# A change to a kernel

A Trainium2 kernel in Tile for eight cores. Each change is traced through the code before it is run; then its result is given, and at the end why.

## The inputs

From the reference program:

~~~python
D_MODEL = 1024
BATCH = 1
SEQ = 1024
DEPTH = 1
N_ATT_HEADS = 4
ATT_DK = 64
ATT_DV = 2 * ATT_DK
ATT_QK_W = N_ATT_HEADS * 2 * ATT_DK
ATT_V_W = N_ATT_HEADS * ATT_DV
Q_BLOCK = 128
CHUNK = 128
SGU_GROUPS = 4
SGU_GROUP_DIM = 128
SGU_W = SGU_GROUPS * SGU_GROUP_DIM
IN_W = 2 * ATT_QK_W + ATT_V_W + 2 * SGU_W
BRANCH_W = ATT_V_W + SGU_W
N_EXPERTS = 16
CAP_FACTOR = 2
D_FF_EXPERT = 2048
EPS = 1e-6
kernel_name = "hybrid_diffattn_sgu_ec_moe_encoder"
_drawn_inputs = setup_float32
def setup_float32(seed: int = 0) -> dict:
    key = jax.random.key(0)
    ks = jax.random.split(key, 24)
    f32 = jnp.float32
    L, D = DEPTH, D_MODEL
    nrm = lambda k, shape, scale: jax.random.normal(k, shape, f32) * scale
    return {
        "x": jax.random.normal(ks[0], (BATCH, SEQ, D), f32),
        "norm_mix_g": 1.0 + nrm(ks[1], (L, D), 0.02),
        "w_in": nrm(ks[2], (L, D, IN_W), D ** -0.5),
        "w_gate": nrm(ks[3], (L, D, 2 * D), D ** -0.5),
        "b_gate": nrm(ks[4], (L, 2 * D), 0.02),
        "lam_q1": nrm(ks[5], (L, ATT_DK), 0.1),
        "lam_k1": nrm(ks[6], (L, ATT_DK), 0.1),
        "lam_q2": nrm(ks[7], (L, ATT_DK), 0.1),
        "lam_k2": nrm(ks[8], (L, ATT_DK), 0.1),
        "subln_g": 1.0 + nrm(ks[9], (L, ATT_DV), 0.02),
        "sgu_ln_g": 1.0 + nrm(ks[10], (L, SGU_W), 0.02),
        "sgu_ln_b": nrm(ks[11], (L, SGU_W), 0.02),
        "sgu_w": nrm(ks[12], (L, SGU_GROUPS, CHUNK, CHUNK), CHUNK ** -0.5),
        "sgu_b": 1.0 + nrm(ks[13], (L, SGU_GROUPS, CHUNK), 0.02),
        "w_branch": nrm(ks[14], (L, BRANCH_W, D), (BRANCH_W // 2) ** -0.5),
        "w_out": nrm(ks[15], (L, D, D), D ** -0.5),
        "norm_ffn_g": 1.0 + nrm(ks[16], (L, D), 0.02),
        "w_router": nrm(ks[17], (L, D, N_EXPERTS), D ** -0.5),
        "w_e_gate": nrm(ks[18], (L, N_EXPERTS, D, D_FF_EXPERT), D ** -0.5),
        "w_e_up": nrm(ks[19], (L, N_EXPERTS, D, D_FF_EXPERT), D ** -0.5),
        "w_e_down": nrm(ks[20], (L, N_EXPERTS, D_FF_EXPERT, D), D_FF_EXPERT ** -0.5),
        "final_norm_g": 1.0 + nrm(ks[21], (D,), 0.02),
    }
def setup_float32(seed=0):
    import zlib
    import numpy as np
    out = dict(_drawn_inputs(seed))
    spreads = {}
    factors = {'b_gate': 8.0,
     'lam_q1': 8.0,
     'lam_k2': 3.091,
     'subln_g': 5.011,
     'sgu_ln_g': 6.726,
     'sgu_ln_b': 7.367,
     'sgu_b': 7.644,
     'norm_ffn_g': 4.49,
     'final_norm_g': 2.749}
    for name, (base, spread) in spreads.items():
        noise = np.random.default_rng([zlib.crc32(name.encode()), seed]).standard_normal(out[name].shape)
        drawn = base * np.exp(spread * noise) if base else spread * noise
        out[name] = __import__('jax').numpy.asarray(drawn.astype(out[name].dtype))
    for name, factor in factors.items():
        out[name] = (out[name] * factor).astype(out[name].dtype)
    return out
def setup_inputs():
    return {k: jnp.asarray(v).astype(jnp.bfloat16) for k, v in setup_float32(0).items()}
~~~

## The kernel

This version passes the check below.

~~~python
import numpy as np
import concourse.bass as bass
import concourse.tile as tile
from concourse import mybir
from concourse import libnrt
BF = mybir.dt.bfloat16
F16 = mybir.dt.float16
F32 = mybir.dt.float32
I32 = mybir.dt.int32
ACT = mybir.ActivationFunctionType
ALU = mybir.AluOpType
AX = mybir.AxisListType
G8 = [list(range(8))]
EPS = 1e-6
ALL = ("core_a", "core_b", "hbm")
def input_shard_spec():
    return {
        "x": (None, ALL, None),
        "w_e_gate": (None, ALL, None, None),
        "w_e_up": (None, ALL, None, None),
        "w_e_down": (None, ALL, None, None),
        "final_norm_g": (ALL,),
    }
def core_tables():
    pos = np.arange(1024, dtype=np.float32)
    r = np.arange(128, dtype=np.float32)
    aug = np.zeros((8, 3, 5, 1024), np.float16)
    bd = np.zeros((8, 128, 128), np.float16)
    for c in range(8):
        s = 2.0 ** (-2.0 * (c // 2 + 1))
        aug[c, 1, 0:2], aug[c, 2, 0:2] = -s * pos, 1.0
        aug[c, 0, 2:5] = 1.0
        aug[c, 1, 2], aug[c, 2, 2] = 1.0, s * pos
        aug[c, 1, 3], aug[c, 2, 3] = -1.0, -s * pos
        bd[c] = -s * np.abs(r[:, None] - r[None, :])
    return aug, bd
def sync_dep(tc, later, earlier):
    tc.add_manual_dep(
        later.ins, earlier.ins.name,
        mybir.DependencyInfo(mybir.DependencyClass.Sync, mybir.DependencyReason.DATA),
        reason="pace",
    )
def kernel(tc, ins, outs):
    nc = tc.nc
    out = outs[0]
    V, S, P, T = nc.vector, nc.scalar, nc.gpsimd, nc.tensor
    aug_np, bd_np = core_tables()
    augd = nc.inline_tensor(aug_np, name="augtab")
    bdd = nc.inline_tensor(bd_np, name="bdtab")
    cst = np.zeros((128, 256), np.float16)
    cst[:, 0:128] = np.eye(128)
    cst[:, 128:256] = np.arange(128)[None, :]
    cstd = nc.inline_tensor(cst, name="csttab")
    colt = np.zeros((128, 8, 2), np.float16)
    colt[:, :, 0] = np.arange(128)[:, None]
    colt[:, :, 1] = 128 * np.arange(8)[None, :]
    coltd = nc.inline_tensor(colt, name="colttab")
    kixd = nc.inline_tensor((1023 - np.arange(1024, dtype=np.int32)).reshape(8, 128, 1), name="kixtab")
    selt = np.zeros((6, 2, 128), np.float16)
    selt[0:3, 0], selt[3:6, 1] = 1.0, 1.0
    seld = nc.inline_tensor(selt, name="seltab")
    RING = 22
    ctx = []
    def pool(**kw):
        p = tc.tile_pool(**kw)
        ctx.append(p)
        return p.__enter__()
    cp = pool(name="const", bufs=1)
    wp = pool(name="wring", bufs=RING)
    sp = pool(name="scratch", bufs=1)
    ps_cm = tc.tile_pool(name="psum", bufs=1, space=bass.MemoryType.PSUM)
    psum = [ps_cm.__enter__()]
    def bank(shape, dt=F32, name="bk", tag="sm"):
        n = {"sm": 1, "av": 1, "s2": 2, "s1": 2, "big": 2}[tag]
        return psum[0].tile(shape, dt, name=name, tag=tag, bufs=n)
    rot = ["sm", "av", "s2", "s2"]
    rotc = [0]
    def sm(shape, dt=F32, name="smt", tag=None):
        if tag is None:
            tag = rot[rotc[0] % len(rot)]
            rotc[0] += 1
        return bank(shape, dt, name, tag)
    def big(shape, dt=F32, name="bigt"):
        return bank(shape, dt, name, "big")
    loads = []
    hold = {}
    def wload(src, shape):
        t = wp.tile([128, 2048], BF, name="wchunk", tag="w")
        a, b = shape
        v = t[:].rearrange("p (a b) -> p a b", a=a)
        i = nc.sync.dma_start(out=v, in_=src)
        lag = 2 if len(loads) < 8 else 3
        if len(loads) >= lag:
            sync_dep(tc, i, loads[-lag])
        if len(loads) in hold:
            sync_dep(tc, i, hold[len(loads)])
        loads.append(i)
        return v
    ms = tc.manual_schedule()
    ms.__enter__()
    S.preload_act_table_set("natural_log_exp_and_others")
    xt = cp.tile([128, 1024], BF, name="xt")
    nc.sync.dma_start(out=xt[:], in_=ins["x"][0])
    cf = cp.tile([128, 256], F16, name="cf")
    S.dma_start(out=cf[:], in_=cstd[:, 0:256])
    vec = cp.tile([8, 128], BF, name="vec")
    S.dma_start(out=vec[:], in_=ins["norm_mix_g"].rearrange("o (k p) -> (o k) p", p=128))
    vecb = cp.tile([25, 128], BF, name="vecb")
    wz = cp.tile([128, 512], BF, name="wz")
    V.memset(wz[:], 0.0)
    epsc = cp.tile([128, 1], F32, name="epsc")
    V.memset(epsc[:], EPS)
    pid = nc.gpsimd.partition_id()
    id16 = cf[:, 0:128]
    iota128 = cf[:, 128:256]
    win = ins["w_in"][0]
    def colchunk(w, c0):
        return wload(w[:, c0:c0 + 256].rearrange("(k p) f -> p k f", p=128), (8, 256))
    wq = [colchunk(win, 256 * i) for i in range(4)]
    dp_cm = tc.tile_pool(name="dense", bufs=1)
    dp = dp_cm.__enter__()
    aug = dp.tile([128, 5, 1024], F16, name="aug")
    V.memset(aug[64:128, :, :], 0.0)
    vaug = dp.tile([128, 8, 132], F16, name="vaug")
    V.memset(vaug[:, :, 128:132], 1.0)
    qa1, qa2, kL, kR, kD = (aug[:, i, :] for i in range(5))
    bdiag = dp.tile([128, 128], F16, name="bdiag")
    P.dma_start(out=aug[64:67, :, :], in_=augd[bass.ds(pid, 1)].rearrange("o r v f -> (o r) v f"))
    P.dma_start(out=bdiag[:], in_=bdd[bass.ds(pid, 1)].rearrange("o p f -> (o p) f"))
    def late_loads():
        lamv = dp.tile([128, 4, 64], BF, name="lamv")
        for i, n in enumerate(["lam_q1", "lam_k1", "lam_q2", "lam_k2"]):
            nc.sync.dma_start(out=lamv[:, i, :], in_=ins[n][0, :].partition_broadcast(128))
        wr = cp.tile([128, 8, 16], BF, name="wr")
        nc.sync.dma_start(out=wr[:], in_=ins["w_router"][0].rearrange("(k p) e -> p k e", p=128))
        sel = cp.tile([6, 2, 128], F16, name="sel")
        nc.sync.dma_start(out=sel[:], in_=seld[:, :, :])
        colb0 = cp.tile([128, 8, 2], F16, name="colb0")
        nc.sync.dma_start(out=colb0[:], in_=coltd[:, :, :])
        return lamv, wr, sel, colb0
    wus = [colchunk(win, 1536 + 256 * i) for i in range(4)]
    wq += [colchunk(win, 1024 + 256 * i) for i in range(2)]
    slg = dp.tile([128, 512], BF, name="slg")
    slb = dp.tile([128, 512], BF, name="slb")
    sbb = dp.tile([128, 512], BF, name="sbb")
    sw = dp.tile([128, 4, 128], BF, name="sw")
    nc.sync.dma_start(out=slg[:], in_=ins["sgu_ln_g"][0, :].partition_broadcast(128))
    nc.sync.dma_start(out=slb[:], in_=ins["sgu_ln_b"][0, :].partition_broadcast(128))
    nc.sync.dma_start(out=sw[:], in_=ins["sgu_w"][0].rearrange("g t s -> t g s"))
    nc.sync.dma_start(out=sbb[:], in_=ins["sgu_b"][0].rearrange("g t -> (g t)").partition_broadcast(128))
    P.dma_start(out=vecb[0:16, :], in_=ins["b_gate"].rearrange("o (k p) -> (o k) p", p=128))
    P.dma_start(out=vecb[16:24, :], in_=ins["norm_ffn_g"].rearrange("o (k p) -> (o k) p", p=128))
    kix = cp.tile([128, 1], I32, name="kix")
    P.dma_start(out=kix[:], in_=kixd[bass.ds(pid, 1)].rearrange("o p f -> (o p) f"))
    P.dma_start(out=vecb[24:25, :], in_=ins["subln_g"][:, :])
    wg = [colchunk(ins["w_gate"][0], 256 * i) for i in range(8)]
    lamv, wr, sel, colb0 = late_loads()
    wb = [colchunk(ins["w_branch"][0], 256 * i) for i in range(4)]
    wo = []
    for h in range(2):
        for c in range(2):
            wo.append(wload(ins["w_out"][0][512 * c:512 * c + 512, 512 * h:512 * h + 512].rearrange("(k p) f -> p k f", p=128), (4, 512)))
    iota1k = cp.tile([128, 1024], F16, name="iota1k")
    gfb = cp.tile([128, 1024], BF, name="gfb")
    nc.sync.dma_start(out=gfb[:], in_=ins["norm_ffn_g"][0, :].partition_broadcast(128))
    glb = cp.tile([128, 128], BF, name="glb")
    nc.sync.dma_start(out=glb[:], in_=ins["final_norm_g"][:].partition_broadcast(128))
    def expert_loads(e):
        g, u, d = [], [], []
        for j in range(8):
            g.append(colchunk(ins["w_e_gate"][0, e], 256 * j))
            u.append(colchunk(ins["w_e_up"][0, e], 256 * j))
        for h in range(2):
            for j in range(4):
                d.append(wload(ins["w_e_down"][0, e][512 * j:512 * j + 512, 512 * h:512 * h + 512].rearrange("(k p) f -> p k f", p=128), (4, 512)))
        return g, u, d
    idb = cp.tile([128, 128], BF, name="idb")
    V.tensor_copy(idb[:], id16)
    idf = cp.tile([128, 128], F32, name="idf")
    V.tensor_copy(idf[:], id16)
    junk = cp.tile([128, 1024], F32, name="junk")
    ss = cp.tile([128, 1], F32, name="ss")
    S.activation(junk[:], xt[:], ACT.Square, accum_out=ss[:])
    rstd = cp.tile([128, 1], F32, name="rstd")
    def rsqrt_act(dst, src, n):
        S.activation(dst, src, ACT.Ln, bias=epsc[:], scale=1.0 / n)
        S.activation(dst, dst, ACT.Exp, scale=-0.5)
    rsqrt_act(rstd[:], ss[:], 1024.0)
    def rsqrt(dst, src, n):
        m = list(dst.shape)
        y, xh, t = (sp.tile(m, F32, name="rq%d" % i, tag="rq%d" % i, bufs=2) for i in range(3))
        V.tensor_scalar(xh[:], src, 1.0 / n, EPS, ALU.mult, ALU.add)
        V.tensor_scalar(y[:].bitcast(I32), xh[:].bitcast(I32), 1, None, ALU.arith_shift_right)
        V.tensor_scalar(y[:].bitcast(I32), y[:].bitcast(I32), -1, 0x5F3759DF, ALU.mult, ALU.add)
        V.tensor_scalar(xh[:], xh[:], -0.5, None, ALU.mult)
        for it in range(2):
            if m[1] == 1:
                V.scalar_tensor_tensor(t[:], y[:], xh[:], y[:], ALU.mult, ALU.mult)
            else:
                V.tensor_tensor(t[:], y[:], y[:], ALU.mult)
                V.tensor_tensor(t[:], t[:], xh[:], ALU.mult)
            V.scalar_tensor_tensor(dst if it == 1 else y[:], t[:], 1.5, y[:], ALU.add, ALU.mult)
    def warm(n, tag="s1"):
        wt = bank([128, 512], F32, "wt", tag)
        for _ in range(n):
            T.matmul(wt[:], wz[:, 0:128], wz[:], start=True, stop=True)
    warm(7)
    vcol = cp.tile([128, 33], F32, name="vcol")
    vps = sm([128, 8], BF, name="vps", tag="av")
    T.transpose(vps[:], vec[:], idb[0:8, 0:8])
    V.tensor_copy(vcol[:, 0:8], vps[:])
    hT = dp.tile([128, 8, 128], F16, name="hT")
    for h in range(2):
        xps = sm([128, 4, 128], BF, name="xps", tag="s2")
        for k in range(4):
            T.transpose(xps[:, k, :], xt[:, 512 * h + 128 * k:512 * h + 128 * k + 128], idb[:])
        V.tensor_tensor(hT[:, 4 * h:4 * h + 4, :], xps[:], vcol[:, 4 * h:4 * h + 4].unsqueeze(2).broadcast_to([128, 4, 128]), ALU.mult)
    RB = dp.tile([128, 128], F32, name="RB")
    def projT(w2, tag=None):
        pt = sm([128, 4, 128], name="projT", tag=tag)
        for c in range(4):
            for k in range(8):
                T.matmul(pt[:, c, :], w2[c // 2][:, k, 128 * (c % 2):128 * (c % 2) + 128], hT[:, k, :], start=k == 0, stop=k == 7)
        return pt
    def projN_half(pt, w2, c):
        for k in range(8):
            T.matmul(pt[:, 256 * c:256 * c + 256], hT[:, k, :], w2[c][:, k, :], start=k == 0, stop=k == 7)
    def projN(w2):
        pt = sm([128, 512], name="projN")
        for c in range(2):
            projN_half(pt, w2, c)
        return pt
    qs = dp.tile([64, 8, 128], F16, name="qs")
    ks = dp.tile([64, 8, 128], F16, name="ks")
    vs = dp.tile([128, 8, 128], F16, name="vs")
    pq = projT(wq[0:2], "sm")
    rbp = bank([128, 128], F32, "rbp", "s1")
    T.matmul(rbp[:], rstd[:].broadcast_to([128, 128]), idf[:], start=True, stop=True)
    S.activation(RB[:], rbp[:], ACT.Copy)
    pk = projT(wq[2:4], "av")
    for dst, pt, sc in ((qs, pq, 0.125), (ks, pk, 1.0)):
        for c in range(2):
            rb = RB[64 * c:64 * c + 64, :].unsqueeze(1).broadcast_to([64, 4, 128])
            V.scalar_tensor_tensor(dst[:, c::2, :], pt[64 * c:64 * c + 64], sc, rb, ALU.mult, ALU.mult)
    with tc.collective(replica_groups=G8, shared_outs=[qa1[0:64, :], kL[0:64, :]], sems=1) as cc:
        (r,) = cc.sems
        n = cc.remote_dma_broadcast_einops(qa1[0:64, :].rearrange("p (r f) -> p r f", r=8), qs[:], remote_sem=r, rearrange="R p S f -> S p R f")
        n += cc.remote_dma_broadcast_einops(kL[0:64, :].rearrange("p (r f) -> p r f", r=8), ks[:], remote_sem=r, rearrange="R p S f -> S p R f")
        cc.wait_inc(r, n, acquire=[qa1[0:64, :], kL[0:64, :]])
    pu = projT(wus[0:2])
    uT = dp.tile([128, 512], F32, name="uT")
    uz = dp.tile([128, 4, 128], F32, name="uz")
    V.tensor_tensor(uz[:], pu[:], RB[:].unsqueeze(1).broadcast_to([128, 4, 128]), ALU.mult)
    S.activation(uT[:], uz[:].rearrange("p c t -> p (c t)"), ACT.Gelu)
    pss = sm([128, 512], name="projN")
    projN_half(pss, wus[2:4], 0)
    sguT = dp.tile([128, 4, 128], F16, name="sguT")
    def v_stage():
        pv = projN(wq[4:6])
        S.activation(vs[:, 0::2, :], pv[:].rearrange("p (h f) -> p h f", h=4), ACT.Copy, scale=rstd[:])
        V.tensor_copy(vs[:, 1::2, :], vs[:, 0::2, :])
        with tc.collective(replica_groups=G8, shared_outs=[vaug[:, :, 0:128]], sems=1) as cc:
            (r,) = cc.sems
            n = cc.remote_dma_broadcast_einops(vaug[:, :, 0:128], vs[:], remote_sem=r, rearrange="R p S f -> S p R f")
            cc.wait_inc(r, n, acquire=[vaug[:, :, 0:128]])
    snt = dp.tile([128, 512], F16, name="sn")
    swT = dp.tile([128, 4, 128], BF, name="swT")
    st6 = dp.tile([128, 6], F32, name="st6")
    mv = dp.tile([128, 2], F32, name="mv")
    srs = dp.tile([128, 1], F32, name="srs")
    def sgu_a():
        V.bn_stats(st6[:], sg[:])
        V.bn_aggr(mv[:], st6[:])
        yield
        y, xh, t = (dp.tile([128, 1], F32, name="sq%d" % i) for i in range(3))
        V.tensor_scalar(xh[:], mv[:, 1:2], EPS, None, ALU.add)
        V.tensor_scalar(y[:].bitcast(I32), xh[:].bitcast(I32), 1, None, ALU.arith_shift_right)
        yield
        V.tensor_scalar(y[:].bitcast(I32), y[:].bitcast(I32), -1, 0x5F3759DF, ALU.mult, ALU.add)
        V.tensor_scalar(xh[:], xh[:], -0.5, None, ALU.mult)
        yield
        for it in range(2):
            V.scalar_tensor_tensor(t[:], y[:], xh[:], y[:], ALU.mult, ALU.mult)
            yield
            V.scalar_tensor_tensor(srs[:] if it else y[:], t[:], 1.5, y[:], ALU.add, ALU.mult)
            yield
        V.tensor_scalar(sg[:], sg[:], mv[:, 0:1], srs[:], ALU.subtract, ALU.mult)
        yield
        V.tensor_tensor(sg[:], sg[:], slg[:], ALU.mult)
        yield
        V.tensor_tensor(snt[:], sg[:], slb[:], ALU.add)
        while True:
            yield
    def sgu_b():
        swp = sm([128, 4, 128], BF, name="swp", tag="sm")
        for g in range(4):
            T.transpose(swp[:, g, :], sw[:, g, :], idb[:])
        S.activation(swT[:], swp[:], ACT.Copy)
    def sgu_c():
        zps = sm([128, 4, 128], name="zps", tag="sm")
        for g in range(4):
            T.matmul(zps[:, g, :], snt[:, 128 * g:128 * g + 128], swT[:, g, :], start=True, stop=True)
        zb = dp.tile([128, 512], F32, name="zb")
        V.tensor_tensor(zb[:], zps[:].rearrange("p g t -> p (g t)"), sbb[:], ALU.add)
        V.tensor_tensor(sguT[:].rearrange("p g t -> p (g t)"), zb[:], uT[:], ALU.mult)
    tg = dp.tile([128, 16, 128], F32, name="tg")
    def gate_pe(gi, tag="sm", pg=None):
        if pg is None:
            pg = projT(wg[2 * gi:2 * gi + 2], tag=tag)
        gz = dp.tile([128, 4, 128], F32, name="gz", tag="gz", bufs=2)
        V.tensor_tensor(gz[:], pg[:], RB[:].unsqueeze(1).broadcast_to([128, 4, 128]), ALU.mult)
        return gi, gz
    def gate_act(gp, cs=range(4)):
        gi, gz = gp
        for c in cs:
            m = 4 * gi + c
            S.activation(tg[:, m, :], gz[:, c, :], ACT.Tanh, bias=bgh[:, m:m + 1], scale=0.5)
    V.tensor_copy(qa2[0:64, :], qa1[0:64, :])
    V.tensor_copy(kD[0:64, :], kL[0:64, :])
    V.tensor_copy(kR[0:64, :], kL[0:64, :])
    oall = dp.tile([128, 8, 128], F16, name="oall")
    negm = dp.tile([128, 8], F16, name="negm")
    rden = dp.tile([128, 8], F32, name="rden")
    s1t, s2t, pTt = {}, {}, {}
    def att_a(j):
        s1 = s1t[j] = bank([128, 1024], F32, "s1", "s1")
        a, b = 128 * j, 128 * j + 128
        for c0 in (0, 512):
            lo, hi = c0, min(c0 + 512, a)
            if lo < hi:
                T.matmul(s1[:, lo:hi], qa1[:, a:b], kL[:, lo:hi], start=True, stop=True)
            lo, hi = max(c0, b), c0 + 512
            if lo < hi:
                T.matmul(s1[:, lo:hi], qa1[:, a:b], kR[:, lo:hi], start=True, stop=True)
            if c0 <= a < c0 + 512:
                T.matmul(s1[:, a:b], qa1[:, a:b], kD[:, a:b], start=True, stop=False)
                T.matmul(s1[:, a:b], id16, bdiag[:], start=False, stop=True)
        V.tensor_reduce(negm[:, j:j + 1], s1[:], axis=AX.X, op=ALU.max, negate=True)
    def att_m(j):
        s2t[j] = sm([128, 4, 128], name="s2", tag="s2")
        mr = s2t[j][64:65, 0, :]
        T.matmul(mr, negm[:, j:j + 1], id16, start=True, stop=True)
        S.activation(qa2[64:65, 128 * j:128 * j + 128], mr, ACT.Copy)
    def att_b(j):
        a, b = 128 * j, 128 * j + 128
        pT = pTt[j] = dp.tile([128, 8, 128], F16, name="pT", tag="pT", bufs=4)
        for h in range(2):
            s2 = s2t[j] if h == 0 else sm([128, 4, 128], name="s2", tag="s2")
            for kt in range(4 * h, 4 * h + 4):
                kk = slice(128 * kt, 128 * kt + 128)
                kv = kL if kt < j else (kR if kt > j else kD)
                T.matmul(s2[:, kt % 4, :], kv[:, kk], qa2[:, a:b], start=True, stop=kt != j)
                if kt == j:
                    T.matmul(s2[:, kt % 4, :], id16, bdiag[:], start=False, stop=True)
            S.activation(pT[:, 4 * h:4 * h + 4, :], s2[:], ACT.Exp)
    def att_c(j, tag="av"):
        av = sm([128, 132], name="avt", tag=tag)
        for kt in range(8):
            T.matmul(av[:, 0:129], pTt[j][:, kt, :], vaug[:, kt, 0:129], start=kt == 0, stop=kt == 7)
        V.reciprocal(rden[:, j:j + 1], av[:, 128:129])
        V.tensor_scalar(oall[:, j, :], av[:, 0:128], rden[:, j:j + 1], None, ALU.mult)
    bgh = cp.tile([128, 16], F32, name="bgh")
    subg = cp.tile([128, 1], F32, name="subg")
    def vecb_cols():
        vpb = sm([128, 26], BF, name="vpb", tag="sm")
        T.transpose(vpb[:, 0:25], vecb[:], idb[0:25, 0:25])
        V.tensor_copy(vcol[:, 8:33], vpb[:, 0:25])
        V.tensor_scalar(bgh[:], vcol[:, 8:24], 0.5, None, ALU.mult)
        V.tensor_scalar(subg[:], vcol[:, 32:33], 1.0 - 0.2, None, ALU.mult)
    nlam = dp.tile([128, 1], F32, name="nlam")
    wrf = cp.tile([128, 8, 16], F32, name="wrf")
    gq = []
    def lam_a():
        lj = dp.tile([128, 2, 64], F32, name="lj")
        V.tensor_tensor(lj[:], lamv[:, 0::2, :], lamv[:, 1::2, :], ALU.mult)
        l2 = dp.tile([128, 2], F32, name="l2")
        V.tensor_reduce(l2[:], lj[:], axis=AX.X, op=ALU.add)
        le = dp.tile([128, 2], F32, name="le")
        S.activation(le[:], l2[:], ACT.Exp)
        return le
    def gate_fill(gi):
        g = gate_pe(gi)
        gq.extend([(g, (0, 1)), (g, (2, 3))])
    fill = {1: [sgu_b], 2: [vecb_cols], 3: [lambda: gate_fill(0)], 6: [sgu_c]}
    LAG = 3
    sgen = sgu_a()
    att_a(0)
    projN_half(pss, wus[2:4], 1)
    sg = dp.tile([128, 512], F32, name="sg")
    S.activation(sg[:], pss[:], ACT.Gelu, scale=rstd[:])
    S.preload_act_table_set("exp_and_others")
    next(sgen)
    att_a(1)
    next(sgen)
    cq = {3: [0], 4: [1, 2], 5: [3], 6: [4], 7: [5, 6, 7]}
    for j in range(8):
        att_m(j)
        if j < 6:
            att_a(j + 2)
            next(sgen)
        att_b(j)
        if j == 0:
            v_stage()
        if gq:
            gate_act(*gq.pop(0))
        for c in cq.get(j, []):
            att_c(c, "sm" if c == 6 else "av")
            next(sgen)
        for f in fill.get(j, []):
            f()
    le = lam_a()
    V.scalar_tensor_tensor(nlam[:], le[:, 1:2], -0.2, le[:, 0:1], ALU.add, ALU.subtract)
    V.tensor_tensor(wrf[:], wr[:], vcol[:, 24:32].unsqueeze(2).broadcast_to([128, 8, 16]), ALU.mult)
    orecv = dp.tile([128, 8, 128], F16, name="orecv")
    with tc.collective(replica_groups=G8, shared_outs=[orecv[:]], sems=1) as cc:
        (r,) = cc.sems
        n = cc.remote_dma_broadcast_einops(orecv[:], oall[:], remote_sem=r, rearrange="R p S f -> S p R f")
        cc.wait_inc(r, n, acquire=[orecv[:]])
    gate_act(gate_pe(1, "s2"))
    gate_act(gate_pe(2, "s2"))
    pg3 = projT(wg[6:8], tag="s2")
    msg = dp.tile([128, 8, 128], F32, name="msg")
    pysg = []
    for h in range(2):
        py = sm([128, 4, 128], name="py", tag=("sm", "av")[h])
        for c in range(4):
            w = wb[2 * h + c // 2]
            for k in range(4):
                T.matmul(py[:, c, :], w[:, 4 + k, 128 * (c % 2):128 * (c % 2) + 128], sguT[:, k, :], start=k == 0, stop=k == 3)
        pysg.append(py)
    at = dp.tile([128, 4, 128], F32, name="at")
    V.scalar_tensor_tensor(at[:], orecv[:, 1::2, :], nlam[:], orecv[:, 0::2, :], ALU.mult, ALU.add)
    ass = dp.tile([128, 4], F32, name="ass")
    asj = dp.tile([128, 2, 128], F32, name="asj")
    for h in range(4):
        V.scalar_tensor_tensor(asj[:, 1, :], at[:, h, :], 1.0, at[:, h, :], ALU.mult, ALU.mult, accum_out=ass[:, h:h + 1])
    rsqrt(ass[:], ass[:], 128.0)
    at16 = dp.tile([128, 4, 128], F16, name="at16")
    V.tensor_tensor(at16[:], at[:], ass[:].unsqueeze(2).broadcast_to([128, 4, 128]), ALU.mult)
    gate_act(gate_pe(3, pg=pg3))
    atp = sm([128, 4, 128], F16, name="atp", tag="s2")
    for h in range(4):
        T.transpose(atp[:, h, :], at16[:, h, :], id16)
    attT = dp.tile([128, 4, 128], F16, name="attT")
    V.tensor_scalar(attT[:], atp[:], subg[:], None, ALU.mult)
    for h in range(2):
        V.scalar_tensor_tensor(msg[:, 4 * h:4 * h + 4, :], tg[:, 8 + 4 * h:12 + 4 * h, :], 1.0, pysg[h][:], ALU.add, ALU.mult)
    mixT = dp.tile([128, 8, 128], F16, name="mixT")
    pys = []
    for h in range(2):
        py = sm([128, 4, 128], name="py", tag="s2")
        for c in range(4):
            w = wb[2 * h + c // 2]
            for k in range(4):
                T.matmul(py[:, c, :], w[:, k, 128 * (c % 2):128 * (c % 2) + 128], attT[:, k, :], start=k == 0, stop=k == 3)
        ya = dp.tile([128, 4, 128], F32, name="ya", tag="ya", bufs=2)
        V.scalar_tensor_tensor(ya[:], tg[:, 4 * h:4 * h + 4, :], 1.0, py[:], ALU.add, ALU.mult)
        V.tensor_tensor(mixT[:, 4 * h:4 * h + 4, :], ya[:], msg[:, 4 * h:4 * h + 4, :], ALU.add)
    x2 = cp.tile([128, 1024], F32, name="x2")
    ssq = dp.tile([128, 2], F32, name="ssq")
    x2T = dp.tile([128, 8, 128], F32, name="x2T")
    x2g = dp.tile([128, 1024], F32, name="x2g")
    h2b = cp.tile([128, 1024], BF, name="h2b")
    pos = [sm([128, 512], name="po", tag="s2"), sm([128, 512], name="po", tag="sm")]
    for kk in range(2):
        for h in range(2):
            for k in range(4 * kk, 4 * kk + 4):
                T.matmul(pos[h][:], mixT[:, k, :], wo[2 * h + kk][:, k % 4, :], start=k == 0, stop=k == 7)
    for h in range(2):
        hs = slice(512 * h, 512 * h + 512)
        V.scalar_tensor_tensor(x2[:, hs], pos[h][:], 0.5, xt[:, hs], ALU.mult, ALU.add)
        P.tensor_tensor(x2g[:, hs], x2[:, hs], gfb[:, hs], ALU.mult)
    lp = sm([128, 16], name="lp", tag="av")
    for h in range(2):
        hs = slice(512 * h, 512 * h + 512)
        S.activation(junk[:, hs], x2[:, hs], ACT.Square, accum_out=ssq[:, h:h + 1])
        xp = sm([128, 4, 128], name="xp", tag="s2")
        for k in range(4):
            T.transpose(xp[:, k, :], x2[:, 512 * h + 128 * k:512 * h + 128 * k + 128], idf[:])
        if h == 0:
            S.activation(x2T[:, 0:4, :], xp[:], ACT.Copy)
        else:
            V.tensor_copy(x2T[:, 4:8, :], xp[:])
    for k in range(8):
        T.matmul(lp[:], x2T[:, k, :], wrf[:, k, :], start=k == 0, stop=k == 7)
    warm(6)
    rs2 = cp.tile([128, 1], F32, name="rs2")
    V.tensor_tensor(rs2[:], ssq[:, 0:1], ssq[:, 1:2], ALU.add)
    rsqrt(rs2[:], rs2[:], 1024.0)
    nmx = dp.tile([128, 1], F32, name="nmx")
    V.tensor_reduce(nmx[:], lp[:], axis=AX.X, op=ALU.max, negate=True)
    V.tensor_tensor(nmx[:], nmx[:], rs2[:], ALU.mult)
    ex = dp.tile([128, 16], F32, name="ex")
    exs = dp.tile([128, 1], F32, name="exs")
    S.activation(ex[:], lp[:], ACT.Exp, bias=nmx[:], scale=rs2[:], accum_out=exs[:])
    rex = dp.tile([128, 1], F32, name="rex")
    V.reciprocal(rex[:], exs[:])
    aff = cp.tile([128, 16, 2], F32, name="aff")
    V.tensor_scalar(aff[:, :, 0], ex[:], rex[:], 1e-30, ALU.mult, ALU.max)
    ai = aff[:].bitcast(I32)
    V.scalar_tensor_tensor(ai[:, :, 1], ai[:, :, 0], -1024, kix[:].broadcast_to([128, 16]), ALU.bitwise_and, ALU.bitwise_or)
    pcs = dp.tile([128, 16, 3], BF, name="pcs")
    res = dp.tile([128, 16], F32, name="res")
    V.tensor_copy(pcs[:, :, 0], aff[:, :, 1])
    V.tensor_tensor(res[:], aff[:, :, 1], pcs[:, :, 0], ALU.subtract)
    V.tensor_copy(pcs[:, :, 1], res[:])
    V.tensor_tensor(pcs[:, :, 2], res[:], pcs[:, :, 1], ALU.subtract)
    apT = sm([48, 128], BF, name="apT", tag="sm")
    T.transpose(apT[:], pcs[:].rearrange("p e f -> p (e f)"), idb[:])
    warm(4)
    affT = cp.tile([48, 128], BF, name="affT")
    hold[37] = V.tensor_copy(affT[:], apT[:])
    S.activation(h2b[:], x2g[:], ACT.Copy, scale=rs2[:])
    affc = cp.tile([128, 8, 2, 2], F32, name="affc")
    affr = cp.tile([6, 8, 128], BF, name="affr")
    dp_cm.__exit__(None, None, None)
    ps_cm.__exit__(None, None, None)
    ps2_cm = tc.tile_pool(name="psum2", bufs=1, space=bass.MemoryType.PSUM, reuse_waits="tile")
    psum[0] = ps2_cm.__enter__()
    fp_cm = tc.tile_pool(name="ffn", bufs=1, reuse_waits="tile")
    fp = fp_cm.__enter__()
    h2all = fp.tile([128, 2, 8, 512], BF, name="h2all", tag="hx")
    x2r = fp.tile([128, 8, 128], F32, name="x2r")
    with tc.collective(replica_groups=G8, shared_outs=[affc[:], affr[:], h2all[:], x2r[:]], sems=4) as cc:
        r0, r1, r2, r3 = cc.sems
        n0 = cc.remote_dma_broadcast_einops(affr[:], affT[:], remote_sem=r0, rearrange="R (S e) t -> S e R t")
        n0 += cc.remote_dma_broadcast_einops(affc[:], aff[:].rearrange("p (s e) f -> p s e f", s=8), remote_sem=r0, rearrange="R p S e f -> S p R e f")
        n1 = cc.remote_dma_broadcast_einops(h2all[:, 0], h2b[:, 0:512], remote_sem=r1, repeat="R p f -> S p R f")
        n3 = cc.remote_dma_broadcast_einops(h2all[:, 1], h2b[:, 512:1024], remote_sem=r3, repeat="R p f -> S p R f")
        n2 = cc.remote_dma_broadcast_einops(x2r[:], x2[:].rearrange("p (s f) -> p s f", s=8), remote_sem=r2, rearrange="R p S f -> S p R f")
        cc.wait_inc(r0, n0, acquire=[affc[:], affr[:]])
        cc.wait_inc(r1, n1, acquire=[h2all[:, 0]])
        cc.wait_inc(r3, n3, acquire=[h2all[:, 1]])
        cc.wait_inc(r2, n2, acquire=[x2r[:]])
    for j in range(8):
        P.tensor_scalar(iota1k[:, 128 * j:128 * j + 128], iota128, float(128 * j), None, ALU.add)
    idx = cp.tile([128, 2], F32, name="idx")
    gval = cp.tile([128, 2], F32, name="gval")
    NA = 4
    st = {}
    def rank_pe(e):
        for bn in ("bp", "bd"):
          bp = st[e, bn] = big([128, 1024], name=bn)
          for h in range(2):
            T.matmul(bp[:, 512 * h:512 * h + 512], sel[:, e, :], affr[:].rearrange("p r t -> p (r t)")[:, 512 * h:512 * h + 512], start=True, stop=True)
    def rank_act(e):
        bp = st[e, "bp"]
        ca = st[e, "ca"] = fp.tile([128, NA + 1], F32, name="ca", tag="ca", bufs=2)
        cj = fp.tile([128, 1024], BF, name="cj", tag="cj")
        for j in range(NA):
            S.activation(cj[:], bp[:], ACT.Sign, bias=affc[:, j, e, 1:2], scale=-1.0, accum_out=ca[:, j:j + 1])
        S.activation(cj[:, 0:512], bp[:, 0:512], ACT.Sign, bias=affc[:, NA, e, 1:2], scale=-1.0, accum_out=ca[:, NA:NA + 1])
    def rank_cnt(e):
        bp, ca = st[e, "bd"], st[e, "ca"]
        cd = fp.tile([128, 8 - NA], F32, name="cd", tag="cd", bufs=2)
        dj = fp.tile([128, 1024], BF, name="dj", tag="dj")
        for j in range(NA, 8):
            c = 512 if j == NA else 0
            V.tensor_scalar(dj[:, c:], bp[:, c:], affc[:, j, e, 1:2], 0.0, ALU.is_gt, ALU.add, accum_out=cd[:, j - NA:j - NA + 1])
        rk = fp.tile([128, 8], F32, name="rk", tag="rk", bufs=2)
        V.tensor_scalar(rk[:, 0:NA], ca[:, 0:NA], -0.5, 511.5, ALU.mult, ALU.add)
        V.tensor_copy(rk[:, NA + 1:], cd[:, 1:])
        V.tensor_scalar(rk[:, NA:NA + 1], ca[:, NA:NA + 1], -0.5, 256.0, ALU.mult, ALU.add)
        V.tensor_tensor(rk[:, NA:NA + 1], rk[:, NA:NA + 1], cd[:, 0:1], ALU.add)
        Pm = st[e, "Pm"] = fp.tile([128, 8, 128], BF, name="Pm", tag="Pm", bufs=2)
        for j in range(8):
            V.tensor_scalar(Pm[:, j, :], iota128, rk[:, j:j + 1], None, ALU.is_equal)
    def cols(e):
        ce = st[e, "ce"] = fp.tile([128, 8, 4], BF, name="ce", tag="ce", bufs=2)
        P.tensor_copy(ce[:, :, 2:4], colb0[:])
        P.tensor_copy(ce[:, :, 0], affc[:, :, e, 0])
        alo = fp.tile([128, 8], F32, name="alo", tag="alo", bufs=2)
        P.tensor_tensor(alo[:], affc[:, :, e, 0], ce[:, :, 0], ALU.subtract)
        P.tensor_copy(ce[:, :, 1], alo[:])
    def gather(e):
        Pm, ce = st[e, "Pm"], st[e, "ce"]
        xsT = st[e, "xsT"] = fp.tile([128, 8, 128], BF, name="xsT", tag="xsT", bufs=2)
        for h in range(2):
            gp = sm([128, 4, 128], name="gp")
            for d in range(4):
                for j in range(8):
                    T.matmul(gp[:, d, :], h2all[:, h, j, 128 * d:128 * d + 128], Pm[:, j, :], start=j == 0, stop=j == 7)
            V.tensor_copy(xsT[:, 4 * h:4 * h + 4, :], gp[:])
        ip = sm([128, 4], name="ip")
        for j in range(8):
            T.matmul(ip[:], Pm[:, j, :], ce[:, j, :], start=j == 0, stop=j == 7)
        ips = fp.tile([128, 4], F32, name="ips", tag="ips", bufs=2)
        V.tensor_copy(ips[:], ip[:])
        V.tensor_tensor(gval[:, e:e + 1], ips[:, 0:1], ips[:, 1:2], ALU.add)
        V.tensor_tensor(idx[:, e:e + 1], ips[:, 2:3], ips[:, 3:4], ALU.add)
    W = {e: expert_loads(e) for e in range(2)}
    idxa = cp.tile([128, 8, 2], F32, name="idxa")
    xs = fp.tile([128, 520], F32, name="xs")
    def gateup(e, f4):
        wge, wue, _ = W[e]
        if f4 == 0:
            st[e, "hid"] = fp.tile([128, 16, 128], BF, name="hid", tag="hid", bufs=2)
        pa = sm([128, 4, 128], name="pa")
        pb = sm([128, 4, 128], name="pb")
        for dst, w in ((pa, wge), (pb, wue)):
            for c in range(4):
                wc = w[2 * f4 + c // 2]
                for k in range(8):
                    T.matmul(dst[:, c, :], wc[:, k, 128 * (c % 2):128 * (c % 2) + 128], st[e, "xsT"][:, k, :], start=k == 0, stop=k == 7)
        sa = fp.tile([128, 4, 128], F32, name="sa", tag="sa", bufs=2)
        S.activation(sa[:], pa[:], ACT.Silu)
        V.tensor_tensor(st[e, "hid"][:, 4 * f4:4 * f4 + 4, :], sa[:], pb[:], ALU.mult)
    def down(e):
        wde = W[e][2]
        ysb = fp.tile([128, 8, 128], BF, name="ysb", tag="ysb", bufs=2)
        for h in range(2):
            pd = sm([128, 512], name="pd")
            for f in range(16):
                T.matmul(pd[:], st[e, "hid"][:, f, :], wde[4 * h + f // 4][:, f % 4, :], start=f == 0, stop=f == 15)
            S.activation(ysb[:, 4 * h:4 * h + 4, :].rearrange("p a b -> p (a b)"), pd[:], ACT.Copy, scale=gval[:, e:e + 1])
        yr = st[e, "yr"] = fp.tile([128, 8, 128], BF, name="yr", tag="yr", bufs=2)
        with tc.collective(replica_groups=G8, shared_outs=[yr[:]], sems=1) as cc:
            (r,) = cc.sems
            n = cc.remote_dma_broadcast_einops(yr[:], ysb[:], remote_sem=r, rearrange="R p S f -> S p R f")
            cc.wait_inc(r, n, acquire=[yr[:]])
    def onehot(e, rng):
        if (e, "PT") not in st:
            st[e, "PT"] = fp.tile([128, 8, 1024], BF, name="PT", tag="PT")
        for rr in rng:
            V.tensor_scalar(st[e, "PT"][:, rr, :], iota1k[:], idxa[:, rr, e:e + 1], None, ALU.is_equal)
    def combine(e):
        comb = big([128, 8, 128], name="comb")
        for i in range(8):
            for rr in range(8):
                T.matmul(comb[:, i, :], st[e, "PT"][:, rr, 128 * i:128 * i + 128], st[e, "yr"][:, rr, :], start=rr == 0, stop=rr == 7)
        V.tensor_tensor(x2r[:], comb[:], x2r[:], ALU.add)
    cols(0)
    cols(1)
    rank_pe(0)
    rank_act(0)
    warm(8, "sm")
    warm(8, "s2")
    rank_cnt(0)
    rank_pe(1)
    rank_act(1)
    gather(0)
    gateup(0, 0)
    rank_cnt(1)
    gateup(0, 1)
    gateup(0, 2)
    gather(1)
    with tc.collective(replica_groups=G8, shared_outs=[idxa[:]], sems=1) as cc:
        (r,) = cc.sems
        n = cc.remote_dma_broadcast_einops(idxa[:], idx[:], remote_sem=r, repeat="R p f -> S p R f")
        cc.wait_inc(r, n, acquire=[idxa[:]])
    for f4 in range(3, 4):
        gateup(0, f4)
        onehot(0, range(0, 4))
        if f4 > 1:
            onehot(0, range(4 * f4 - 8, 4 * f4 - 4))
    down(0)
    gateup(1, 0)
    gateup(1, 1)
    pieces = [(0, 1, 0), (1, 1, 65), (2, 2, 130), (4, 2, 260), (6, 2, 390)]
    x3 = fp.tile([128, 4160], F32, name="x3", tag="hx")
    x3p = [x3[:, 8 * o:8 * (o + 65 * ni)].rearrange("p (r f) -> p r f", r=8) for _, ni, o in pieces]
    P.memset(x3[:], 0.0)
    combine(0)
    gateup(1, 2)
    onehot(1, range(0, 4))
    gateup(1, 3)
    onehot(1, range(4, 8))
    down(1)
    warm(11, "av")
    S.preload_act_table_set("natural_log_exp_and_others")
    x3f = fp.tile([128, 8, 128], F32, name="x3f")
    sqj = fp.tile([128, 128], F32, name="sqj")
    for p, (i0, ni, o) in enumerate(pieces):
        cb = sm([128, 2, 128], name="cb", tag="s2")
        for i in range(ni):
            for rr in range(8):
                q = 128 * (i0 + i)
                T.matmul(cb[:, i, :], st[1, "PT"][:, rr, q:q + 128], st[1, "yr"][:, rr, :], start=rr == 0, stop=rr == 7)
        pp = slice(i0, i0 + ni)
        V.tensor_tensor(x3f[:, pp, :], cb[:, 0:ni], x2r[:, pp, :], ALU.add)
        for i in range(ni):
            S.activation(sqj[:], x3f[:, i0 + i, :], ACT.Square, accum_out=xs[:, o + 64 * ni + i:o + 64 * ni + i + 1])
        V.tensor_tensor(xs[:, o:o + 64 * ni].bitcast(BF).rearrange("p (i f) -> p i f", i=ni), x3f[:, pp, :], glb[:].unsqueeze(1).broadcast_to([128, ni, 128]), ALU.mult)
    NP = len(pieces)
    with tc.collective(replica_groups=G8, shared_outs=[x3[:]], sems=NP) as cc:
        for arm in tc.SwitchCoreId([mybir.EngineType.Pool], n=128):
            me = arm.logical % 8
            base = arm.logical - me
            root = libnrt.logical_to_physical_core_id(base)
            to = libnrt.PhysicalAddress.from_phys(root)
            mask = libnrt.get_dma_mask_from_physical(arm.pa.phys, root)
            for p, (i0, ni, o) in enumerate(pieces):
                cc.remote_dma(x3p[p][:, me, :], xs[:, o:o + 65 * ni], remote_sem=cc.sems[p], pid=to.pnc, routing_id=to.rid, dma_engine_mask=mask)
            if me == 0:
                tot = sum(bin(libnrt.get_dma_mask_from_physical(libnrt.logical_to_physical_core_id(base + r), root)).count("1") for r in range(8))
                for p in range(NP):
                    cc.wait_inc(cc.sems[p], tot, acquire=[x3p[p]])
    fss = fp.tile([128, 8], F32, name="fss")
    for p, (i0, ni, o) in enumerate(pieces):
        pp = slice(i0, i0 + ni)
        V.tensor_reduce(fss[:, pp], x3p[p][:, :, 64 * ni:65 * ni].rearrange("p r i -> p i r"), axis=AX.X, op=ALU.add)
        rsqrt_act(fss[:, pp], fss[:, pp], 1024.0)
        oi = fp.tile([128, 2, 1024], BF, name="oi", tag="oi", bufs=3)
        for i in range(ni):
            V.tensor_scalar(oi[:, i, :].rearrange("p (r f) -> p r f", r=8), x3p[p][:, :, 64 * i:64 * i + 64].bitcast(BF), fss[:, i0 + i:i0 + i + 1], None, ALU.mult)
        nc.sync.dma_start(out=out[0, 128 * i0:128 * (i0 + ni), :].rearrange("(i p) d -> p i d", p=128), in_=oi[:, 0:ni])
    ms.__exit__(None, None, None)
    fp_cm.__exit__(None, None, None)
    ps2_cm.__exit__(None, None, None)
    for p in reversed(ctx):
        p.__exit__(None, None, None)
~~~

## The check

Each version is built for the chip and then run in the instruction-level simulator with its race detector on. The run must end, and the outputs must be finite and agree with the reference within bounds. A version can fail by a data race, a semaphore race, a deadlock, NaN or inf, wrong values, a read of memory that it has not written, or a refusal by the build. The simulator fills memory that was never written with NaN and refuses most reads of bytes that still belong to an earlier tile. Tile gives a tile its slot at its first write; tiles of one tag take their slots in the order in which the code first writes them, while other ready work may be reordered; a deadlock over slots is found when the kernel is built.

## Change 1, to the kernel above

~~~diff
--- before.py
+++ after.py
@@ -216,7 +216,7 @@
             T.transpose(xps[:, k, :], xt[:, 512 * h + 128 * k:512 * h + 128 * k + 128], idb[:])
         V.tensor_tensor(hT[:, 4 * h:4 * h + 4, :], xps[:], vcol[:, 4 * h:4 * h + 4].unsqueeze(2).broadcast_to([128, 4, 128]), ALU.mult)
     RB = dp.tile([128, 128], F32, name="RB")
-    def projT(w2, tag=None):
+    def projT(w2, tag=None, hT=hT):
         pt = sm([128, 4, 128], name="projT", tag=tag)
         for c in range(4):
             for k in range(8):
@@ -304,17 +304,17 @@
         V.tensor_tensor(zb[:], zps[:].rearrange("p g t -> p (g t)"), sbb[:], ALU.add)
         V.tensor_tensor(sguT[:].rearrange("p g t -> p (g t)"), zb[:], uT[:], ALU.mult)
     tg = dp.tile([128, 16, 128], F32, name="tg")
-    def gate_pe(gi, tag="sm", pg=None):
-        if pg is None:
-            pg = projT(wg[2 * gi:2 * gi + 2], tag=tag)
-        gz = dp.tile([128, 4, 128], F32, name="gz", tag="gz", bufs=2)
-        V.tensor_tensor(gz[:], pg[:], RB[:].unsqueeze(1).broadcast_to([128, 4, 128]), ALU.mult)
-        return gi, gz
+    hTn = dp.tile([128, 8, 128], F16, name="hTn")
+    def norm_h(h):
+        hs = slice(4 * h, 4 * h + 4)
+        V.tensor_tensor(hTn[:, hs, :], hT[:, hs, :], RB[:].unsqueeze(1).broadcast_to([128, 4, 128]), ALU.mult)
+    def gate_pe(gi, tag="sm"):
+        return gi, projT(wg[2 * gi:2 * gi + 2], tag=tag, hT=hTn)
     def gate_act(gp, cs=range(4)):
-        gi, gz = gp
+        gi, pg = gp
         for c in cs:
             m = 4 * gi + c
-            S.activation(tg[:, m, :], gz[:, c, :], ACT.Tanh, bias=bgh[:, m:m + 1], scale=0.5)
+            S.activation(tg[:, m, :], pg[:, c, :], ACT.Tanh, bias=bgh[:, m:m + 1], scale=0.5)
     V.tensor_copy(qa2[0:64, :], qa1[0:64, :])
     V.tensor_copy(kD[0:64, :], kL[0:64, :])
     V.tensor_copy(kR[0:64, :], kL[0:64, :])
@@ -337,15 +337,18 @@
                 T.matmul(s1[:, a:b], id16, bdiag[:], start=False, stop=True)
         V.tensor_reduce(negm[:, j:j + 1], s1[:], axis=AX.X, op=ALU.max, negate=True)
     def att_m(j):
-        s2t[j] = sm([128, 4, 128], name="s2", tag="s2")
-        mr = s2t[j][64:65, 0, :]
+        if j < 6:
+            s2t[j] = sm([128, 4, 128], name="s2", tag="s2")
+            mr = s2t[j][64:65, 0, :]
+        else:
+            mr = bank([128, 128], F32, "mr", "s1")[64:65, :]
         T.matmul(mr, negm[:, j:j + 1], id16, start=True, stop=True)
         S.activation(qa2[64:65, 128 * j:128 * j + 128], mr, ACT.Copy)
     def att_b(j):
         a, b = 128 * j, 128 * j + 128
         pT = pTt[j] = dp.tile([128, 8, 128], F16, name="pT", tag="pT", bufs=4)
         for h in range(2):
-            s2 = s2t[j] if h == 0 else sm([128, 4, 128], name="s2", tag="s2")
+            s2 = s2t[j] if h == 0 and j < 6 else sm([128, 4, 128], name="s2", tag="s2")
             for kt in range(4 * h, 4 * h + 4):
                 kk = slice(128 * kt, 128 * kt + 128)
                 kv = kL if kt < j else (kR if kt > j else kD)
@@ -358,7 +361,7 @@
         for kt in range(8):
             T.matmul(av[:, 0:129], pTt[j][:, kt, :], vaug[:, kt, 0:129], start=kt == 0, stop=kt == 7)
         V.reciprocal(rden[:, j:j + 1], av[:, 128:129])
-        V.tensor_scalar(oall[:, j, :], av[:, 0:128], rden[:, j:j + 1], None, ALU.mult)
+        return V.tensor_scalar(oall[:, j, :], av[:, 0:128], rden[:, j:j + 1], None, ALU.mult)
     bgh = cp.tile([128, 16], F32, name="bgh")
     subg = cp.tile([128, 1], F32, name="subg")
     def vecb_cols():
@@ -381,7 +384,7 @@
     def gate_fill(gi):
         g = gate_pe(gi)
         gq.extend([(g, (0, 1)), (g, (2, 3))])
-    fill = {1: [sgu_b], 2: [vecb_cols], 3: [lambda: gate_fill(0)], 6: [sgu_c]}
+    fill = {1: [sgu_b, lambda: norm_h(0)], 2: [vecb_cols, lambda: norm_h(1)], 3: [lambda: gate_fill(0)], 6: [sgu_c]}
     LAG = 3
     sgen = sgu_a()
     att_a(0)
@@ -392,9 +395,12 @@
     next(sgen)
     att_a(1)
     next(sgen)
-    cq = {3: [0], 4: [1, 2], 5: [3], 6: [4], 7: [5, 6, 7]}
+    cq = {3: [0], 4: [1], 5: [2, 3], 6: [4], 7: [5, 6, 7]}
     for j in range(8):
-        att_m(j)
+        if j < 7:
+            att_m(j)
+        if j == 6:
+            att_m(7)
         if j < 6:
             att_a(j + 2)
             next(sgen)
@@ -404,10 +410,11 @@
         if gq:
             gate_act(*gq.pop(0))
         for c in cq.get(j, []):
-            att_c(c, "sm" if c == 6 else "av")
+            olast = att_c(c, "sm" if c in (3, 6) else "av")
             next(sgen)
         for f in fill.get(j, []):
             f()
+    sync_dep(tc, loads[24], olast)
     le = lam_a()
     V.scalar_tensor_tensor(nlam[:], le[:, 1:2], -0.2, le[:, 0:1], ALU.add, ALU.subtract)
     V.tensor_tensor(wrf[:], wr[:], vcol[:, 24:32].unsqueeze(2).broadcast_to([128, 8, 16]), ALU.mult)
@@ -418,7 +425,8 @@
         cc.wait_inc(r, n, acquire=[orecv[:]])
     gate_act(gate_pe(1, "s2"))
     gate_act(gate_pe(2, "s2"))
-    pg3 = projT(wg[6:8], tag="s2")
+    gate_act(gate_pe(3, "s2"))
+    S.preload_act_table_set("natural_log_exp_and_others")
     msg = dp.tile([128, 8, 128], F32, name="msg")
     pysg = []
     for h in range(2):
@@ -437,14 +445,13 @@
     rsqrt(ass[:], ass[:], 128.0)
     at16 = dp.tile([128, 4, 128], F16, name="at16")
     V.tensor_tensor(at16[:], at[:], ass[:].unsqueeze(2).broadcast_to([128, 4, 128]), ALU.mult)
-    gate_act(gate_pe(3, pg=pg3))
+    for h in range(2):
+        V.scalar_tensor_tensor(msg[:, 4 * h:4 * h + 4, :], tg[:, 8 + 4 * h:12 + 4 * h, :], 1.0, pysg[h][:], ALU.add, ALU.mult)
     atp = sm([128, 4, 128], F16, name="atp", tag="s2")
     for h in range(4):
         T.transpose(atp[:, h, :], at16[:, h, :], id16)
     attT = dp.tile([128, 4, 128], F16, name="attT")
     V.tensor_scalar(attT[:], atp[:], subg[:], None, ALU.mult)
-    for h in range(2):
-        V.scalar_tensor_tensor(msg[:, 4 * h:4 * h + 4, :], tg[:, 8 + 4 * h:12 + 4 * h, :], 1.0, pysg[h][:], ALU.add, ALU.mult)
     mixT = dp.tile([128, 8, 128], F16, name="mixT")
     pys = []
     for h in range(2):
@@ -486,7 +493,7 @@
     warm(6)
     rs2 = cp.tile([128, 1], F32, name="rs2")
     V.tensor_tensor(rs2[:], ssq[:, 0:1], ssq[:, 1:2], ALU.add)
-    rsqrt(rs2[:], rs2[:], 1024.0)
+    rsqrt_act(rs2[:], rs2[:], 1024.0)
     nmx = dp.tile([128, 1], F32, name="nmx")
     V.tensor_reduce(nmx[:], lp[:], axis=AX.X, op=ALU.max, negate=True)
     V.tensor_tensor(nmx[:], nmx[:], rs2[:], ALU.mult)
@@ -696,14 +703,23 @@
                 for p in range(NP):
                     cc.wait_inc(cc.sems[p], tot, acquire=[x3p[p]])
     fss = fp.tile([128, 8], F32, name="fss")
-    for p, (i0, ni, o) in enumerate(pieces):
+    def fin_ss(p):
+        i0, ni, o = pieces[p]
         pp = slice(i0, i0 + ni)
         V.tensor_reduce(fss[:, pp], x3p[p][:, :, 64 * ni:65 * ni].rearrange("p r i -> p i r"), axis=AX.X, op=ALU.add)
         rsqrt_act(fss[:, pp], fss[:, pp], 1024.0)
+    def fin_out(p):
+        i0, ni, o = pieces[p]
         oi = fp.tile([128, 2, 1024], BF, name="oi", tag="oi", bufs=3)
         for i in range(ni):
             V.tensor_scalar(oi[:, i, :].rearrange("p (r f) -> p r f", r=8), x3p[p][:, :, 64 * i:64 * i + 64].bitcast(BF), fss[:, i0 + i:i0 + i + 1], None, ALU.mult)
         nc.sync.dma_start(out=out[0, 128 * i0:128 * (i0 + ni), :].rearrange("(i p) d -> p i d", p=128), in_=oi[:, 0:ni])
+    fin_ss(0)
+    fin_ss(1)
+    for p in range(NP):
+        if p >= 1 and p + 1 < NP:
+            fin_ss(p + 1)
+        fin_out(p)
     ms.__exit__(None, None, None)
     fp_cm.__exit__(None, None, None)
     ps2_cm.__exit__(None, None, None)
~~~

### Trace

1. Hunks in order.
   - `projT` gains the default `hT=hT`.
   - `gate_pe` loses `gz`. A new SBUF tile `hTn` [128,8,128] F16 is filled by `norm_h`, and `gate_act` now reads PSUM `pg`.
   - `att_m` for j = 6, 7 uses a bank of tag `s1`; `att_b` follows.
   - `att_c` returns its last instruction.
   - `fill` gains two `norm_h` calls.
   - `cq` moves head 2 to j=5, and `att_m(7)` moves to j=6.
   - Head 3 uses tag `sm`, and `sync_dep(tc, loads[24], olast)` is new.
   - The gate 3 activation moves up, an ACT table preload is added, and `msg` moves up.
   - `rs2` uses `rsqrt_act`.
   - The tail is split into `fin_ss` and `fin_out`.

2. Default argument. `hT = dp.tile(...)` stands above `def projT`, so the default binds the filled tile. The calls for `pq`, `pk` and `pu` pass no `hT` and are unchanged.

3. `hTn` values. Who writes it before the first read? `fill[1]` runs `norm_h(0)` over slices 0..3, and `fill[2]` runs `norm_h(1)` over 4..7. `fill[3]` runs `gate_fill(0)`, whose `projT(..., hT=hTn)` is the first reader. Both halves exist by then, and Tile orders the V write before the T read. `RB` is row-broadcast rstd indexed by token, and the token is the last axis of `hT`. So hT·RB before the contraction equals the old product with `RB` after it. The operand stays F16 beside BF weights, as before. Removing `gz` frees 2×2048 bytes and `hTn` takes 2048, so space shrinks.

4. `gate_act` on PSUM. ScalarE may read PSUM by the Trainium skill's PSUM page; the input is fp32 [128,128] and the output is SBUF `tg`. `bgh` is written by `vecb_cols` at j=2, and the first `gate_act` is at j=4.

5. Slot lifetime of tag `sm` (one slot). Does the longer-held `pg` block anything? `gate_fill(0)` writes it at the end of j=3. Pops happen at j=4 for c = 0, 1 and at j=5 for c = 2, 3. The next `sm` tiles are `att_c(3, "sm")` at j=5, after the pop, then `zps` at j=6 and `att_c(6,"sm")` at j=7. At j=4 only `att_c(1)` runs, on `av`. In engine order the last S read of `pg` depends on nothing later, so there is no cycle.

6. `pT`, four slots. `att_b(4)` needs `pT` 0 released; `att_c(0)` ran at j=3. `att_b(5)` needs head 1, done at j=4. `att_b(6)` and `att_b(7)` need heads 2 and 3, both done at j=5. Each release precedes its claim in code, and all eight heads 0, 1, 2, 3, 4, 5, 6, 7 are covered.

7. `att_m` for 6 and 7. Tag `s1` has two slots; the last holders are `s1` 6 (from `att_a(6)` at j=4) and `s1` 7 (`att_a(7)` at j=5). `mr` 6 takes the slot that the `negm` reduce of 6 frees, and `mr` 7 takes that of 7. Both reduces precede j=6 on V. `negm[:, 7:8]` is therefore written before `att_m(7)`. The matmul writes only partition 64 with `start=True`, and the copy reads exactly that row into `qa2[64:65, ...]`, columns 768..1023, before `att_b(6)` and `att_b(7)` read them. Bank use is unchanged: sm 1, av 1, s2 2, s1 4, total 8.

8. `s2t` for j ≥ 6 is never set. `att_b` tests `h == 0 and j < 6`, so it takes a fresh `s2` tile for both halves. No missing key. Each column group starts with `start=True`.

9. The generator. Calls to `next(sgen)`: 2 before the loop, 6 for j < 6, 8 in `cq`. `snt` is written at call 10. By the end of j=4 the calls are 2+5+2 = 9 (one in `cq[3]`, one in `cq[4]`), and the top of j=5 makes 10. `sgu_c` at j=6 reads `snt` afterwards, so that read is covered.

10. `sync_dep(tc, loads[24], olast)`: an instruction written earlier waits for one written later. Which load is it? Counts: wq 0..3, wus 4..7, wq 8..9, wg 10..17, wb 18..21, wo 22..25; so it is `wo[2]`. Does `olast` (head 7's scaling on V) need anything behind `loads[24]` on the sync queue? Behind it stand `wo[3]`, `gfb`, `glb`, the expert chunks and the output stores. Attention uses wq, wus, wg 0 and 1, sgu vectors, `vecb`, all ahead of it or on Pool. `lamv`, `wr`, `sel` and `colb0` are also ahead. So there is no data cycle.

11. Could the build refuse such a backward-looking edge? With RING = 22, `loads[22]` to `loads[25]` already need slots 0 to 3, freed only by the `projT(wq[...])` matmuls written further down. The scheduler therefore already holds those loads for later-written instructions. One question remains: do the q, k and v broadcasts go through the sync queue, behind the stalled load? The explicit remote DMAs sit in a `SwitchCoreId([mybir.EngineType.Pool])` arm, which points to Pool; the broadcast helper's issuing engine is not printed. No printed line puts it on sync.

12. Gates 1 to 3 on tag `s2`, two slots. Gate 3's `projT` needs gate 1's slot, whose `gate_act` is written before. The py tiles in `pysg` use `sm` and `av`. `msg` now follows the ass chain on V, but its inputs, `tg[:, 8:16]` from gates 2 and 3 and `pysg`, are all written above. `atp` on `s2` needs a gate slot freed by S; no loop arises.

13. Preload and `rs2`. Tanh ends with gate 3; after it come Copy, Square, Ln and Exp. The ScalarE page of the Trainium skill names `natural_log_exp_and_others` as holding both Exp and Ln, and copy-like functions as filler. The opening of the kernel uses Square and Copy under the same set. `rsqrt_act(rs2[:], rs2[:], 1024.0)` reads V's sum, writes in place elementwise, then Exp(-0.5·) gives rsqrt of mean plus EPS; `epsc` lives in `cp`. One token's affinities may shift by rounding, which could flip a near tie in ranking. The earlier two-step Newton form had a similar order of error, so a failing difference is unlikely.

14. Tail. Order: ss0, ss1, out0, ss2, out1, ss3, out2, ss4, out3, out4. Each `fin_ss(p)` precedes `fin_out(p)`. `fss` ranges 0:1, 1:2, 2:4, 4:6, 6:8 are disjoint. `oi` has three slots, and each is freed by a store that depends only on earlier V work.

15. Weighing. No certain fault was found. The riskiest new access is the edge on `loads[24]`: it would hang only if something attention needs lay behind it. The load count and the slot waits already present on loads 22 to 25 close that as far as the printed lines go. The `s1` reuse for `mr` is closed by the `negm` reduces at j=4 and j=5. The forecast is that the version passes.

Verdict before the run: it passes the check (chance of passing: 85 in 100).

### Result

The version passed the check.

## Why change 1 passed

A near version deadlocked:

~~~text
concourse.bass_interp.DeadlockException: Deadlock detected!
Tile avt_640 (needed by I-641, InstMatmult from kernel.py::362) is waiting for a slot of tag 'sm' of pool 'psum' (bufs=1); all of that tag's slots are held by projT_569.
If the tiles on a line above must be live at the same time, raise bufs= for their tag or give some of them another tag.
Core 0, ins I-205, InstDMACopy from kernel.py::91 deadlocked waiting for instruction I-772, InstTensorScalarPtr from kernel.py::364 to complete in instruction I-205
Core 0, ins I-207, InstDMACopy from kernel.py::91 deadlocked waiting for instruction I-205, InstDMACopy from kernel.py::91 to start in instruction I-207
[cut]
~~~

From that version to this one:

~~~diff
--- before.py
+++ after.py
@@ -396,5 +396,5 @@
     att_a(1)
     next(sgen)
-    cq = {3: [0], 4: [1, 2], 5: [3], 6: [4], 7: [5, 6, 7]}
+    cq = {3: [0], 4: [1], 5: [2, 3], 6: [4], 7: [5, 6, 7]}
     for j in range(8):
         if j < 7:
@@ -411,5 +411,5 @@
             gate_act(*gq.pop(0))
         for c in cq.get(j, []):
-            olast = att_c(c, "sm" if c in (2, 6) else "av")
+            olast = att_c(c, "sm" if c in (3, 6) else "av")
             next(sgen)
         for f in fill.get(j, []):
~~~

The easiest place to break is the single slot of tag `sm`. `gate_act` now reads `pg` in PSUM directly, so the tile written by `gate_fill(0)` at j=3 stays held until the second pop of `gq` at j=5, where columns (2, 3) are read. No other `sm` tile may be needed in between.

The lines that keep this are `cq = {3: [0], 4: [1], 5: [2, 3], ...}` and `"sm" if c in (3, 6) else "av"`. At j=4 only head 1 runs, on `av`. The first later claim on `sm` is head 3 at j=5, after the pop.

The near version ran heads 1 and 2 at j=4, with head 2 on `sm`. Its matmul `I-641` waited for `avt_640` while `projT_569`, the gate 0 tile (the last `sm` tile written before head 2), held the slot. The pop that frees it stood after `att_b(5)` on ScalarE, whose `Exp` needs matmuls queued behind `I-641`, so the cycle closed. `I-205`, likely `loads[24]`, waiting on `I-772` is a consequence: `olast` is never reached.

In the kernel before the change VectorE multiplied `pg` into `gz` at once and freed the bank, and heads 1 to 4 all ran on `av`, so `sm` was not claimed again before `zps` at j=6. The rule, one slot with `bufs=1`, comes from the message and the code.

On a chip. No chip run of this version is shown, and a pass in the simulator leaves that open.

The trace in hindsight. The forecast was right. Step 5 decided it: it follows the `sm` slot from j=3 to the pops at j=4 and j=5 and finds head 3 claiming it only afterwards. Step 15 ranks the `loads[24]` edge as riskiest; the near run shows the slot was. That edge is in both versions, and the pass settles it: it closes no cycle. Step 11 rested on an unprinted line, the engine that issues the broadcast, and step 13 on a guess that the two rsqrt forms err alike; the pass settles both for this check only. Recounted: `loads[24]` is `wo[2]`, and `snt` is written at generator call 10, before `sgu_c`.

To carry over. When a change makes a consumer read a PSUM tile of a one-slot tag directly instead of a prompt copy, list every later claim on that slot and check that each stands after the last read, or that this read needs nothing queued behind the claim, in the order of each engine's queue.
